# A change to a kernel

A Trainium2 kernel in raw Bass. Each change is traced through the code before it is run; then its result is given, and at the end why.

## The inputs

From the reference program:

~~~python
D_MODEL = 1024
BATCH = 1
SEQ = 512
DEPTH = 2
DEC_BATCH = 8
DEC_SEQ = 1
PAST_LEN = 1024
PAGE_SIZE = 128
N_HEADS = 16
HEAD_DIM = D_MODEL // N_HEADS
N_KV_HEADS = 4
GROUP = N_HEADS // N_KV_HEADS
ROPE_FRACTION = 4
ROPE_THETA = 500000.0
N_IDX_HEADS = 8
IDX_DIM = 64
TOPK_MAX = 256
D_FF = 2816
CONV_W = 3
Q_BLOCK = 128
N_MIXERS = 2
N_A_LAYERS = (DEPTH + 1) // 2
N_B_LAYERS = DEPTH // 2
EPS = 1e-6
FORGET_BIAS_MEAN = 4.0
QKV_COLS = (N_HEADS + 2 * N_KV_HEADS) * HEAD_DIM
IN_A_COLS = QKV_COLS + N_IDX_HEADS * IDX_DIM + IDX_DIM + N_IDX_HEADS
IN_B_COLS = QKV_COLS + N_HEADS
A_SPLITS = (N_HEADS * HEAD_DIM, (N_HEADS + N_KV_HEADS) * HEAD_DIM, QKV_COLS,
            QKV_COLS + N_IDX_HEADS * IDX_DIM, QKV_COLS + N_IDX_HEADS * IDX_DIM + IDX_DIM)
B_SPLITS = (N_HEADS * HEAD_DIM, (N_HEADS + N_KV_HEADS) * HEAD_DIM, QKV_COLS)
kernel_name = 'hybrid_dsa_fox_convffn_adaln_step'
~~~

The reference program's inputs, by name, type and shape:

~~~text
x_prompt: float32 [1, 512, 1024]
x_sample: float32 [8, 1, 1024]
cache_k_a: float32 [1, 80, 128, 4, 64]
cache_v_a: float32 [1, 80, 128, 4, 64]
cache_kidx_a: float32 [1, 80, 128, 64]
cache_k_b: float32 [1, 80, 128, 4, 64]
cache_v_b: float32 [1, 80, 128, 4, 64]
cache_logf_b: float32 [1, 80, 128, 16]
state_conv: float32 [2, 8, 2, 2816]
page_table: int32 [8, 8]
c_prompt: float32 [1, 1024]
c_sample: float32 [8, 1024]
w_ada: float32 [2, 1024, 6144]
b_ada: float32 [2, 6144]
g_mix: float32 [2, 1024]
g_ffn: float32 [2, 1024]
w_in_a: float32 [1, 1024, 2120]
w_o_a: float32 [1, 1024, 1024]
w_in_b: float32 [1, 1024, 1552]
b_f: float32 [1, 16]
w_o_b: float32 [1, 1024, 1024]
w_up: float32 [2, 1024, 5632]
conv_w: float32 [2, 3, 2816]
conv_b: float32 [2, 2816]
w_down: float32 [2, 2816, 1024]
g_final: float32 [1024]
~~~

## The kernel

This version passes the check below. Parts that the changes do not touch are left out, as marked.

~~~python
from contextlib import ExitStack
import numpy as np
import concourse.bass as bass
from concourse import mybir
F32 = mybir.dt.float32
F32R = mybir.dt.float32r
I32 = mybir.dt.int32
ALU = mybir.AluOpType
ACT = mybir.ActivationFunctionType
AX = mybir.AxisListType
ds = bass.ds
P = 128
D = 1024
SEQ = 512
NS = 8
TOK = SEQ + NS
HT = TOK // 2
KC = D // P
NH, NKV, HD = 16, 4, 64
GR = NH // NKV
NIH = 8
PAST, PAGE = 1024, 128
# ... lines 23 to 40 left out
PC = 256
R = 4
HK = 4
# ... lines 44 to 53 left out
K_ROT = K_HG + NKV
K_COS = K_ROT + 128
K_SIN = K_COS + TOK
K_TRI = K_SIN + TOK
K_CAU = K_TRI + 896
K_N = K_CAU + 512
def lane(b):
# ... lines 61 to 74 stand in the diff
            ("up0h", [(s, W) for s in (1, 2)], 1),
            ("ada1h", [(s, W) for s in (3, 0)], 1),
            ("up0", [(s, W) for s in (1, 2, 1, 2)], 5),
            ("ada1", [(s, W) for s in (3, 0, 3, 0)], 5),
            ("dn0", [(s, W) for s in (1, 2, 3, 0, 1, 2)], 2),
            ("head1", [(s, W) for s in (3, 0)], 1),
            ("fg1", [(1, W)], 1),
            ("logf", [(2, W * NS)], 1),
            ("q1", [(3, W)], 4),
            ("K1", [(s, W) for s in (0, 1, 2, 3)], 1),
            ("V1", [(s, W) for s in (0, 1, 2, 3)], 1),
# ... lines 86 to 124 left out
def used(sec, i, j, h=1):
    return half_no(sec, i, j, h) + 3
# ... lines 127 to 130 left out
def build(nc, I, O):
    with ExitStack() as ctx:
# ... lines 133 to 135 left out
        def S(name):
            if name not in sems:
                sems[name] = ctx.enter_context(nc.semaphore(name))
            return sems[name]
        ps = ctx.enter_context(nc.psum_tensor("ps", [P, 8, 512], F32))
        def pair(p, rows=P, lo=0):
            return ps[lo:lo + rows, 2 * p:2 * p + 2, 0:HT]
        const = sb("const", [P, K_N])
        ident = const[:, K_ID:K_ID + P]
        swap = const[:, K_ROT:K_ROT + P]
# ... lines 146 to 169 left out
        sq = sb("sq", [P, 2, TOK])
        rt = sb("rt", [P, TOK])
# ... lines 172 to 178 left out
        at = [0]
        def part(n, reset=None):
# ... lines 181 to 198 left out
        OT = part(KC * TOK).rearrange("p (k t) -> p k t", k=KC)
# ... lines 200 to 207 left out
        scs = part(PAST + 1)
# ... lines 209 to 223 left out
        iwbd = part(NS)
        Rsb = fm.rearrange("p b t -> p (b t)")[0:64, 0:PAST + 1]
        raw2 = part(2 * TOK, work0).rearrange("p (b t) -> p b t", b=2)
# ... lines 227 to 242 left out
        at[0] = A_N - KC * TOK
# ... lines 244 to 261 left out
        def v520(a):
            return a.rearrange("p (a t) -> p a t", a=2)
# ... lines 264 to 270 left out
        def slot_free(sp, sec, i, j):
            s, before, _ = fill(sec, i, j)
            sp.wait_ge(S(f"ring_free{s}"), before)
# ... lines 274 to 311 left out
        def load_panel(sp, sec, i, j, w, k0, nk, c0, cols=PC):
            s = slot_free(sp, sec, i, j)
            src = w.rearrange("(k p) c -> p k c", p=P)[:, k0:k0 + nk, ds(c0, cols)]
            sp.dma_start(panel_view(s, cols)[:, 0:nk, :], src).then_inc(S(f"ring_full{s}"), 16)
        def load_x(eng, t):
            eng.dma_start(xload[:, t, :], I["x_prompt"][0][t * P:t * P + P, :]).then_inc(S(f"in_x{t}"), 16)
        def load_ada(sp, sec, i, j, n):
            load_panel(sp, sec, i, j, I["w_ada"][n // (NADA // 2)], 0, KC, n % (NADA // 2) * PC)
# ... lines 320 to 330 left out
        def _(sp):
            sp.dma_start(const[:, 0:K_ROT], I["const"][:, 0:K_ROT]).then_inc(S("in_vec"), 16)
            sp.dma_start(cload[0:1, :], I["c_prompt"]).then_inc(S("in_vec"), 16)
            sp.dma_start(cload[1:CC, :], I["c_sample"]).then_inc(S("in_vec"), 16)
            sp.dma_start(vrow[0:DEPTH * NADA, :], I["b_ada"].rearrange("l (m p) -> (l m) p", p=P)).then_inc(S("in_vec"), 16)
            for n, g in enumerate(("g_mix", "g_ffn")):
                sp.dma_start(vrow2[16 * n:16 * n + 16, :], I[g].rearrange("l (m p) -> (l m) p", p=P)).then_inc(S("in_vec"), 16)
            sp.dma_start(vrow2[32:40, :], I["g_final"].rearrange("(m p) -> m p", p=P)).then_inc(S("in_vec"), 16)
            for t in range(2):
                load_x(sp, t)
            for x in range(8):
                load_panel(sp, "ada0a", x // 4, x % 4, I["w_ada"][0], 0, KC, x * PC)
                if x == 3:
                    sp.dma_start(const[:, K_ROT:K_N], I["const"][:, K_ROT:K_N]).then_inc(S("in_const"), 16)
            wa = I["w_in_a"][0]
# ... lines 346 to 361 stand in the diff
                    load_panel(sp, f"up{l}h", 0, j, I["w_up"][l], 0, KC, j * FF)
                if l == 0:
                    for j in range(2):
                        load_ada(sp, "ada1h", 0, j, NUP + j)
                with sp.Fori(0, 5) as i:
                    for j in range(4):
                        load_panel(sp, f"up{l}", i, j, I["w_up"][l], 0, KC, (i * 2 + (1 + j // 2)) * PC + (j % 2) * FF)
                        if l == 0 and j % 2 == 1:
                            for x in range(j - 1, j + 1):
                                load_panel(sp, "ada1", i, x, I["w_ada"][1], 0, KC, (i * 4 + (NUP + 2 + x - NADA // 2)) * PC)
                with sp.Fori(0, 2) as i:
                    for j in range(6):
                        load_panel(sp, f"dn{l}", i, j, I["w_down"][l], *GROUPS[j // 2], (i * 2 + j % 2) * PC)
        def split_high(act, sec, i, j, h, nk=HK, cols=PC):
            s, _, full = fill(sec, i, j)
            if h == 0:
                act.wait_ge(S(full_name(sec, s)), full)
            act.wait_ge(S("w_used"), half_no(sec, i, j, h) + 1)
            act.activation(wH[:, h, 0:nk, 0:cols], panel_view(s)[:, HK * h:HK * h + nk, 0:cols], ACT.Copy).then_inc(S("w_hi"), 1)
        def split_low(eng, sec, i, j, h, nk=HK, cols=PC, sem="w_lo"):
            s, _, _ = fill(sec, i, j)
            eng.wait_ge(S("w_hi"), half_no(sec, i, j, h) + 1)
            eng.tensor_tensor(wL[:, h, 0:nk, 0:cols], panel_view(s)[:, HK * h:HK * h + nk, 0:cols],
                              wH[:, h, 0:nk, 0:cols].bitcast(F32), ALU.subtract).then_inc(S(sem), 1)
        def half_ready(pe, sec, i, j, h):
            s, _, _ = fill(sec, i, j)
            pe.wait_ge(S("w_lo"), half_no(sec, i, j, h) + 1)
            if h == 1:
                pe.sem_inc(S(f"ring_free{s}"), 1)
        def mm_tile(pe, h, t, p, k0, nk, first, last, wait=None):
            for kc in range(nk):
                if wait is not None:
# ... lines 394 to 400 left out
        def mm_half(pe, h, pairs, k0, nk, first, last, wait=None, mid=None):
            for t, p in enumerate(pairs):
                ins = mm_tile(pe, h, t, p, k0, nk, first, last, wait if t == 0 else None)
                if t == 0 and mid is not None:
                    ins.then_inc(S(mid), 1)
            ins.then_inc(S("w_used"), 1)
        def mm_panel(pe, sec, i, j, pairs, wait=None):
            for h in range(2):
                half_ready(pe, sec, i, j, h)
                mm_half(pe, h, pairs, HK * h, HK, h == 0, h == 1, wait)
        def ada_panel(pe, sec, i, j, bank):
            s = panel_ready(pe, sec, i, j)
            for kc in range(KC):
                q = 32 * (kc % 4)
                ins = pe.matmul(ps[q:q + 32, bank, 0:PC], cT[:, kc, :], panel_view(s)[:, kc, :], start=(kc < 4), stop=(kc >= 4))
            panel_used(ins, s)
        early_rows = kmore[:, 0:2 * PC].rearrange("p (b c) -> p b c", b=2)
        early_taps = rt[:, 0:FC * NS].rearrange("p (k c) -> p k c", k=FC)
        def ada_turn(pe, n, x, bank, rows=sq):
            pe.wait_ge(S("ad_row"), n + 1)
            for m in range(2):
                c = CC * m
                ins = pe.matmul(ps[:, bank, c:c + CC], rows[:, x % 2, m * P:m * P + P], const[:, K_SUM:K_SUM + CC], start=True, stop=True)
            ins.then_inc(S("ad_turn"), 1)
        def ada_row(act, sec, i, j, x, bank, rows=sq):
            s, before, _ = fill(sec, i, j)
            act.wait_ge(S(f"ring_free{s}"), before + 1)
            act.activation(rows[:, x % 2, 0:PC], ps[:, bank, 0:PC], ACT.Copy).then_inc(S("ad_row"), 1)
        def ada_result(act, n, bank):
            act.wait_ge(S("ad_turn"), n + 1)
            for m in range(2):
                mt, c = n * 2 + m, CC * m
                ins = act.activation(ada[:, ds(mt, 1), :].rearrange("p o c -> p (o c)"), ps[:, bank, c:c + CC], ACT.Identity,
                                     bias=badaT[:, ds(mt, 1)])
            ins.then_inc(S("ad_out"), 1)
# ... lines 436 to 442 left out
        def act_ada(act, sec, panels, n0):
            per = len(RING[sec][0])
            for x in range(panels + 1):
                if x < panels:
                    if x >= 2:
                        act.wait_ge(S("ad_turn"), n0 + x - 1)
# ... lines 449 to 463 left out
        def pe_row(pe, n, kc):
            pe.wait_ge(S("rms_sq"), n * KC + kc + 1)
            add_rows(pe, sq[:, kc % 2, :], kc == 0, kc == KC - 1).then_inc(S("rms_sum"), 1)
# ... lines 467 to 487 left out
        def act_root(act, n):
            act.activation(scrap2[0:1, :], epsc[0:1, :], ACT.Sqrt)
            act.wait_ge(S("rms_sum"), summed(n, KC - 1))
            act.activation(v520(rt[:, :]), pair(0), ACT.Sqrt, bias=epsc[:, 0:1], scale=1.0 / D).then_inc(S("rms_rt"), 1)
        def dve_rms(dve, n):
# ... lines 493 to 496 left out
            dve.reciprocal(rt[:, :], rt[:, :]).then_inc(S("rms_ri"), 1)
            dve.wait_ge(S("rms_ri"), n + 1)
        def normed(eng, n, kc):
            eng.tensor_tensor(hT[:, kc, :], xT[:, kc, :], rt[:, :], ALU.mult).then_inc(S("rms_t"), 1)
        def act_mod(act, n, shift):
            for kc in range(KC + 1):
# ... lines 503 to 508 left out
                if kc >= 1:
                    act.wait_ge(S("rms_v"), n * KC + kc)
                    act.wait_ge(S("rms_s"), n * KC + kc)
                    act.activation(hH[:, kc - 1, :], hT[:, kc - 1, :], ACT.Copy).then_inc(S("rms_hi"), 1)
        def pool_rms(pool, n):
            for kc in range(1, KC - 2):
                pool.wait_ge(S("rms_sq"), n * KC + kc + 1)
                pool.tensor_tensor(rt[:, :], rt[:, :], sq[:, kc % 2, :], ALU.add).then_inc(S("rms_acc"), 1)
                pool.wait_ge(S("rms_acc"), 5 * (n - 1) + kc)
        def pool_mod(pool, n, shift):
            pool.wait_ge(S("rms_mod"), n + 1)
            for kc in range(KC):
# ... lines 521 to 523 left out
                pool.tensor_tensor(hs, hs, shift[:, kc, 1:CC], ALU.add).then_inc(S("rms_s"), 1)
        def dve_gain(dve, n, scale, gain):
            dve.scalar_tensor_tensor(out=modA[:, :, :], in0=scale, scalar=1.0, in1=gain.unsqueeze(2).to_broadcast([P, KC, CC]),
                                     op0=ALU.add, op1=ALU.mult).then_inc(S("rms_mod"), 1)
# ... lines 528 to 556 left out
        def pe_fdots(pe):
# ... lines 558 to 564 left out
            pe.sem_inc(S(f"ring_free{s}"), 1)
# ... lines 566 to 592 left out
        def act_gate(act):
            z, e = zf.rearrange("p (t h) -> p t h", t=5), zg.rearrange("p (t h) -> p t h", t=5)
            act.wait_ge(S("gate_pe"), 1)
            act.activation(v520(fgraw), pair(3), ACT.Copy).then_inc(S("fg_raw"), 1)
# ... lines 597 to 602 left out
        def act_cum(act):
            act.wait_ge(S("gate_pe"), 4)
            for g in range(NKV):
                act.activation(kaug[HD:HD + NH, g, 0:SEQ], ps[HD:HD + NH, 0, :], ACT.Copy, scale=const[HD:HD + NH, K_HG + g:K_HG + g + 1])
            act.wait_ge(S("gate_pe"), 3)
            for c in range(2):
                ins = act.activation(by_token(lfT)[:, 4 * c:4 * c + 4, :], ps[:, 4 + c, :].rearrange("p (n k) -> p n k", n=4), ACT.Copy)
            ins.then_inc(S("lf_past"), 1)
        def dve_gate(dve):
# ... lines 612 to 619 left out
            dve.tensor_tensor(zf[0:NS, QT * NH:5 * NH], ps[0:NS, 5, QT * NH:5 * NH], bfb[0:NS, :], ALU.add).then_inc(S("gate_dve"), 1)
# ... lines 621 to 623 left out
            dve.tensor_tensor(lgx[0:NS, :].rearrange("p (b h) -> p b h", h=NH), const[0:NS, K_E16:K_E16 + P].rearrange("p (b h) -> p b h", h=NH),
                              lf[0:NS, QT, :].unsqueeze(1).to_broadcast([NS, NS, NH]), ALU.mult).then_inc(S("gate_dve"), 1)
            dve.wait_ge(S("gate_pe"), 4)
            dve.tensor_copy(ckS[HD:HD + NH, :], ps[HD:HD + NH, 0, :]).then_inc(S("gate_dve"), 1)
        def dve_cum(dve):
# ... lines 629 to 632 left out
            dve.tensor_reduce(lfT[:, PAST:PAST + 1], ps[:, 1, P:P + NS], AX.X, ALU.add).then_inc(S("lf_past"), 1)
# ... lines 634 to 636 left out
        def pe_head(pe, l):
            tag, sec = f"hd{l}", f"head{l}"
            T = TILES[l]
            for t in range(len(T) + 2):
                if t < len(T) and T[t][1] == 0:
                    if t:
                        pe.wait_ge(S(f"{tag}_raw"), t)
                    pairs = [u % 2 for u in range(t, t + tiles_in(l, T[t][0]))]
# ... lines 645 to 681 left out
        def act_head(act, l):
            tag = f"hd{l}"
            T = TILES[l]
            def tok_major(t):
# ... lines 686 to 690 left out
                act.activation(new[0:NS, c0:c0 + rows], ps[0:NS, 7, 0:rows], ACT.Copy).then_inc(S(f"{tag}_tok"), 1)
# ... lines 692 to 696 left out
            for t in range(len(T) + 2):
                if t < len(T):
# ... lines 699 to 702 left out
                    act.wait_ge(S("w_used"), used(sec, 0, pn))
# ... lines 704 to 712 left out
                    act.activation(v520(raw[0:rows, t % 3, :]), pair(t % 2, rows), ACT.Copy).then_inc(S(f"{tag}_raw"), 1)
# ... lines 714 to 736 left out
        def dve_head(dve, l):
            tag = f"hd{l}"
            T = TILES[l]
            ch = Chain(dve)
            for t in range(len(T)):
# ... lines 742 to 761 left out
                dve.tensor_tensor(out, sq[0:rows, 0, :], sq[0:rows, 1, :], ALU.add).then_inc(S(f"{tag}_fm"), 1)
# ... lines 763 to 774 left out
        def pool_head(pool, l):
            tag = f"hd{l}"
            T = TILES[l]
            for t in range(len(T)):
# ... lines 779 to 787 left out
                    in_turn(pool, pool.tensor_copy(kaug[0:HD, 2 * t + 1, :], src[HD:P, :]))
                    ins = pool.tensor_copy(knT[:, t, :], src[:, SEQ:TOK])
                else:
                    in_turn(pool, pool.tensor_copy(ikT[0:HD, :], src[0:HD, :]))
                    ins = pool.tensor_copy(ikT[HD:P, :], src[0:HD, :])
# ... lines 793 to 798 stand in the diff
                s = 1 + b // 4
                pe.wait_ge(S(full_name("kidx", s)), fill("kidx", 0, b // 4)[2])
                pe.wait_ge(S("sk_evac"), b + 1)
                for n in range(NPG // 2):
                    c = b % 4 * NPG * HD + n * P
                    ins = pe.transpose(ps[:, 4, n * P:n * P + P], ring[:, s, c:c + P], ident)
                ins.then_inc(S("sk_turn"), 1)
                if b % 4 == 3:
                    pe.wait_ge(S("sk_turn"), b + 1)
                    pe.sem_inc(S(f"ring_free{s}"), 1)
            def dots(b):
                if b == 0:
                    pe.wait_ge(S("sk_qz"), 1)
                pe.wait_ge(S("sk_evac"), b + 2)
                for e in range(2):
                    lo = HD * e
# ... lines 815 to 820 stand in the diff
                if u >= 1:
                    pe.wait_ge(S("sc_relu"), u)
                for o in range(2):
                    lo = HD * o
                    ins = pe.matmul(ps[:, o, 0:w], iqN[lo:lo + HD, hp, qt * P:qt * P + P], ikT[lo:lo + HD, 0:w], start=True, stop=True)
# ... lines 826 to 866 stand in the diff
                    act.wait_ge(S("stores"), 16 * STORES[0])
# ... lines 868 to 873 stand in the diff
                if u >= 2:
                    act.wait_ge(S("sc_acc"), 2 * u - 2)
# ... lines 876 to 887 stand in the diff
            for e in range(2):
# ... lines 889 to 900 stand in the diff
                for o in range(2):
                    ins = pool.tensor_copy(diag[HD * e:HD * e + HD, :, o:NIH:2],
                                           iqN[HD * o:HD * o + HD, :, SEQ:TOK].rearrange("p h b -> p b h"))
# ... lines 904 to 909 stand in the diff
                              ikws[0:NS, HD:72].unsqueeze(1).to_broadcast([NS, NS, NIH]), ALU.mult).then_inc(S("sk_iwx"), 1)
            for u in range(3 * NIH):
                qt, h = u // NIH + 1, u % NIH
                w = (qt + 1) * P
                dve.wait_ge(S("sc_relu"), u // 2 + 1)
                iw, x = ikw[:, qt, HD + h:HD + h + 1], relu[:, u // 2 % 2, u % 2, 0:w]
                if h == 0:
                    ins = dve.tensor_scalar(sc[:, qt - 1, 0:w], x, iw, None, ALU.mult)
                else:
                    ins = dve.scalar_tensor_tensor(out=sc[:, qt - 1, 0:w], in0=x, scalar=iw, in1=sc[:, qt - 1, 0:w], op0=ALU.mult, op1=ALU.add)
                ins.then_inc(S("sc_acc"), 1)
                dve.wait_ge(S("sc_acc"), u + 1)
                if h == NIH - 1:
                    ch.link(dve.tensor_tensor(sc[:, qt - 1, 0:w], sc[:, qt - 1, 0:w], const[:, K_CAU + SEQ - w:K_CAU + SEQ], ALU.add))
        def dve_topk(dve):
            ch = Chain(dve)
            dve.tensor_copy(maskP[:, 0, 0:P], const[:, K_CAU + SEQ - P:K_CAU + SEQ])
            for qt in range(1, QT):
# ... lines 928 to 930 left out
                    ch.link(dve.max(m8, scores))
                    ch.link(dve.match_replace(scores, m8, scores, TAKEN))
                dve.tensor_scalar(maskP[:, qt, 0:w], sc[:, qt - 1, 0:w], 0.5 * TAKEN, NEG, ALU.is_gt, ALU.mult)
        KB_BANKS = (0, 1, 2, 3, 6, 7)
# ... lines 935 to 949 stand in the diff
                if t == 1:
# ... lines 951 to 961 stand in the diff
            return ins
        def pe_busy(pe, bank, n):
            for _ in range(n):
                pe.matmul(ps[:, bank, 0:PC], wH[:, 0, 0, 0:P], wH[:, 0, 1, :], start=True, stop=True)
        def pe_keys(pe, l, m):
            s = panel_ready(pe, f"K{l}", 0, m // 4)
            pe.wait_ge(S("sp_ka"), m + 1 + 16 * l)
            pe_busy(pe, 2 * QPAIR + m % 2, 4)
            pe_turn(pe, pages_view(s, PC), m % 4, 2 * QPAIR + m % 2).then_inc(S("sp_kat"), 1)
# ... lines 971 to 975 left out
        def pe_units(pe, l, g, n, nxt):
            K = HD + NH
            pe.wait_ge(S("at_q"), n * 2 + 3)
            for u in range(NU + 5):
                if u < NU:
                    qt, hh = u // GR, u % GR
                    w = (qt + 1) * P
                    if u >= 2:
                        pe.wait_ge(S("at_sm"), n * NU + (u - 1))
                    pe.matmul(ps[:, u % 2, 0:w], qst[0:K, hh, qt * P:qt * P + P],
                              kaug[0:K, ds(g, 1), 0:w].rearrange("p o t -> p (o t)"), start=True, stop=True).then_inc(S("at_s"), 1)
                v = u - 2
                if 0 <= v < NU:
                    qt = v // GR
                    pe.wait_ge(S("at_p"), n * NU + (v + 1))
                    if v >= 2:
                        pe.wait_ge(S("at_pt"), n * NU + (v - 1))
# ... lines 993 to 996 left out
                if 0 <= v < NU:
                    qt, hh = v // GR, v % GR
                    pe.wait_ge(S("at_pt"), n * NU + (v + 1))
                    if hh == 0 and qt >= 1:
                        pe.wait_ge(S("at_on"), n * QT + qt)
                    for kb in range(qt + 1):
                        ins = pe.matmul(ps[:, 4, hh * HD:hh * HD + HD], PT[:, v % 2, kb * P:kb * P + P],
                                        Vt[:, kb, ds(g * HD, HD)], start=(kb == 0), stop=(kb == qt))
                    ins.then_inc(S("at_o"), 1)
                v = u - 5
                if 0 <= v < NU and v % GR == GR - 1:
                    qt = v // GR
                    pe.wait_ge(S("at_on"), n * QT + (qt + 1))
                    pe.wait_ge(S("at_ot"), n * QT + (qt + 1))
# ... lines 1011 to 1030 stand in the diff
        def act_raw(act, l, i, n, t):
            if t == 0:
                act.wait_ge(S("at_mm"), n + 1)
            else:
# ... lines 1035 to 1043 stand in the diff
            copy(qst[0:HD, 2 * t, :], raw2[0:HD, t, :])
            copy(qst[0:HD, 2 * t + 1, :], raw2[HD:P, t, :]).then_inc(S("at_q"), 1)
        def act_attn(act, l):
            n0 = l * NKV
            def to_place(n):
                if l == 0:
                    act.wait_ge(S("at_rope"), n * 2 + 1)
# ... lines 1051 to 1057 stand in the diff
                        act.wait_ge(S("at_nm"), n * NU + (u + 1))
                        if u >= 2:
                            act.wait_ge(S("at_tr"), n * NU + (u - 1))
                        act.activation(Pr[:, u % 2, 0:w], Sm[:, u % 2, 0:w], ACT.Exp, bias=nm[:, u:u + 1],
                                       accum_out=lsum[:, u:u + 1]).then_inc(S("at_p"), 1)
                    v = u - 2
                    if 0 <= v:
                        w = (v // GR + 1) * P
                        act.wait_ge(S("at_tr"), n * NU + (v + 1))
# ... lines 1067 to 1073 stand in the diff
                            act_raw(act, l, nxt, n + 1, u // 15)
# ... lines 1075 to 1102 stand in the diff
                    dve.wait_ge(S("at_raw"), n * 2 + 2)
                to_qst(dve, dve.tensor_copy, l, n, 1)
            def outputs(g, n, qt):
                dve.wait_ge(S("at_o"), n * NU + (qt * GR + GR))
                dve.reciprocal(rl[:, qt * GR:qt * GR + GR], lsum[:, qt * GR:qt * GR + GR]).then_inc(S("at_rl"), 1)
                dve.wait_ge(S("at_rl"), n * QT + (qt + 1))
                dve.tensor_tensor(On[:, qt % 2, :].rearrange("p (h d) -> p h d", h=GR),
                                  ps[:, 4, 0:PC].rearrange("p (h d) -> p h d", h=GR),
                                  rl[:, qt * GR:qt * GR + GR].unsqueeze(2).to_broadcast([P, GR, HD]), ALU.mult)\
# ... lines 1112 to 1116 left out
            def units(g, n, nxt):
                for u in range(NU + 4):
                    if u >= GR + 3 and (u - 4) % GR == GR - 1:
                        qt = (u - 4) // GR
                        outputs(g, n, qt)
                    if u < NU:
                        qt, hh = u // GR, u % GR
                        w = (qt + 1) * P
                        mask = maskP[:, qt, 0:w] if l == 0 else const[:, K_CAU + SEQ - w:K_CAU + SEQ]
                        dve.wait_ge(S("at_s"), n * NU + (u + 2))
                        if u >= 2:
                            dve.wait_ge(S("at_p"), n * NU + (u - 1))
                        settle(dve)
                        dve.tensor_tensor_reduce(Sm[:, u % 2, 0:w], ps[:, u % 2, 0:w], mask, SCALE, -3e38, ALU.add, ALU.max, mx[:, u:u + 1])\
                            .then_inc(S("at_sm"), 1)
                        dve.wait_ge(S("at_sm"), n * NU + (u + 1))
                        if l == 0:
                            dve.tensor_scalar(nm[:, u:u + 1], mx[:, u:u + 1], -1.0, None, ALU.mult).then_inc(S("at_nm"), 1)
                        else:
                            c = cq[:, qt, ds(g * GR + hh, 1)]
                            dve.tensor_tensor(mx[:, u:u + 1], mx[:, u:u + 1], c, ALU.add).then_inc(S("at_mc"), 1)
                            dve.wait_ge(S("at_mc"), g * NU + (u + 1))
                            dve.tensor_tensor(nm[:, u:u + 1], c, mx[:, u:u + 1], ALU.subtract).then_inc(S("at_nm"), 1)
                    if l == 0 and u < NU:
                        dve.wait_ge(S("tk_step"), n * NU + (u + 1))
                        settle(dve, 1)
                        if u % 2 == 0:
                            dve.max(small[0:NS, 0:8], scs[0:NS, :]).then_inc(S("tk_step"), 1)
                        else:
                            dve.match_replace(scs[0:NS, :], small[0:NS, 0:8], scs[0:NS, :], TAKEN).then_inc(S("tk_step"), 1)
# ... lines 1147 to 1162 stand in the diff
            with dve.Fori(0, NKV - 1) as g:
                units(g, g + n0, g + 1)
            units(NKV - 1, n0 + NKV - 1, None)
            if l == 0:
                assert 4 * NU == 2 * NSEL_S // 8
                dve.wait_ge(S("tk_step"), 1 + 4 * NU)
                dve.tensor_scalar(scs[0:NS, :], scs[0:NS, :], 0.5 * TAKEN, NEG, ALU.is_gt, ALU.mult)
        def pool_attn(pool, l):
# ... lines 1171 to 1173 left out
            for g in range(NKV):
                n, half = g + l * NKV, 64 * (g % 2)
                pool.wait_ge(S("at_q"), n * 2 + 2 + 1)
                for hh in range(GR):
                    for s in range(2):
                        ins = pool.tensor_copy(Qz[half:half + 64, g // 2, 4 * s:4 * s + 4, 16 * s + g * GR + hh],
# ... lines 1180 to 1190 stand in the diff
            for c in range(2):
                if l == 0:
                    pe.matmul(ps[:, 4 + c, :], const[0:NS, K_E16:K_E16 + P], by_token(biasS)[0:NS, 4 * c:4 * c + 4, :], start=True, stop=False)
                else:
                    pe.matmul(ps[:, 4 + c, :], ident, by_token(biasS)[:, 4 * c:4 * c + 4, :], start=True, stop=False)
# ... lines 1196 to 1220 left out
            for n in range(4):
                half, s = n // 2, n % 2
# ... lines 1223 to 1250 left out
            pe.matmul(ps[:, 7, :], zeros, const[:, 0:512], start=False, stop=True).then_inc(S("sp_ov"), 1)
# ... lines 1252 to 1259 left out
        def act_samp(act, l):
# ... lines 1261 to 1269 left out
            act.activation(PTs[:, 0:4, :].rearrange("p j c -> p (j c)"), ps[:, 0, :], ACT.Copy).then_inc(S("sp_pts"), 1)
            act.wait_ge(S("sp_ptr"), 2 + 2 * l)
            act.activation(pnT[0:NS, :], ps[0:NS, 2, 0:P], ACT.Copy).then_inc(S("sp_pts"), 1)
            for h in range(2):
                act.activation(hH[:, HK * h:HK * h + HK, 0:SEQ], OT[:, HK * h:HK * h + HK, 0:SEQ], ACT.Copy).then_inc(S("o_hi"), 1)
# ... lines 1275 to 1282 left out
        def o_low(dve, l, n, cols):
            k = slice(0, KC) if n == 2 else slice(HK * n, HK * n + HK)
            dve.wait_ge(S("o_hi"), 3 * l + n + 1)
            dve.tensor_tensor(hL[:, k, cols], OT[:, k, cols], hH[:, k, cols].bitcast(F32), ALU.subtract).then_inc(S("o_lo"), 1)
        def dve_samp(dve, l):
# ... lines 1288 to 1296 left out
            dve.tensor_scalar(ssm[:, 2:3], ssm[:, 1:2], -SCALE, None, ALU.mult).then_inc(S("sp_nm"), 1)
            dve.wait_ge(S("sp_e"), 2 + 2 * l)
            dve.tensor_scalar(pnx, diag16, ssm[:, 4:5], None, ALU.mult).then_inc(S("sp_pb"), 1)
# ... lines 1300 to 1335 left out
        def act_out(act, l):
            act.activation(hH[:, :, SEQ:TOK], OT[:, :, SEQ:TOK], ACT.Copy).then_inc(S("o_hi"), 1)
# ... lines 1338 to 1340 left out
        def dve_out(dve, l):
            ch = Chain(dve)
            o_low(dve, l, 2, slice(SEQ, TOK))
            for j in range(5):
# ... lines 1345 to 1347 left out
                if j >= 1:
                    for m in (2 * j - 2, 2 * j - 1):
                        if m == KC - 2:
                            dve.wait_ge(S("o_mid"), l + 1)
                        else:
                            dve.wait_ge(S("w_used"), used(f"o{l}", 0, j - 1))
                        residual(dve, ch.link, l, 2, m, m % 4).then_inc(S(f"o{l}_res"), 1)
                        dve.wait_ge(S(f"o{l}_res"), m + 1)
        def pe_up(pe, l):
            tag = f"up{l}"
            def two(sec, i, q, k, wait=None):
                pe.wait_ge(S("up_afree"), k * 2 + (l * FC + 2))
                if l == 0:
                    pe.wait_ge(S("ad_out"), k * 2 + NUP)
# ... lines 1362 to 1376 left out
                mm_tile(pe, 1, 1, 3, HK, HK, False, True).then_inc(S("w_used"), 1)
# ... lines 1378 to 1390 left out
        def act_up(act, l):
            tag = f"up{l}"
            def out(f, t):
# ... lines 1394 to 1397 left out
                act.activation(v520(aS[:, t, 2:2 + TOK]), pair(2 * t), ACT.Copy).then_inc(S("up_afree"), 1)
# ... lines 1399 to 1480 left out
        def pe_down(pe, l):
            tag = f"dn{l}"
            for i in range(2):
                for n in range(len(GROUPS)):
                    for q in range(2):
# ... lines 1486 to 1489 left out
                        for h, nk in halves_of(n):
# ... lines 1491 to 1493 left out
                            mm_half(pe, h, (2 * q, 2 * q + 1), HK * h, nk, n == 0 and h == 0, n == 2 and h == 1,
                                    mid="dn_mid" if (i, n, q, h) == (1, 2, 1, 1) else None)
# ... lines 1496 to 1556 left out
        def _(pe):
# ... lines 1558 to 1613 left out
            for n in range(FIN_GROUPS):
                t, half = n // 2, n % 2
# ... lines 1616 to 1625 left out
        def _(act):
# ... lines 1627 to 1693 left out
            for n in range(FIN_GROUPS):
                t, half = n // 2, n % 2
# ... lines 1696 to 1799 left out
def _constants():
# ... lines 1801 to 1803 left out
    half = HD // 4 // 2
# ... lines 1805 to 1843 left out
def kernel(**inputs):
# ... lines 1845 to 1847 left out
    arrays, I, O = {}, {}, {}
    def give(name, a):
        a = np.ascontiguousarray(a)
        arrays[f"in_{name}"] = a
        I[name] = nc.dram_tensor(f"in_{name}", a.shape, mybir.dt.from_np(a.dtype), kind="ExternalInput").ap()
# ... lines 1853 to 1857 left out
    const, hsel = _constants()
# ... lines 1859 to 1865 left out
~~~

## The check

Each version is built for the chip and then run in the instruction-level simulator with its race detector on. The run must end, and the outputs must be finite and agree with the reference within bounds. A version can fail by a data race, a semaphore race, a deadlock, NaN or inf, wrong values, a read of memory that it has not written, or a refusal by the build. The simulator fills memory that was never written with NaN and refuses most reads of bytes that still belong to an earlier tile. The race detector takes semaphore waits and drains, with what follows from them, as order. Queue order serves between TensorE's matmuls and transposes, except in the row-tile case below; on another engine it does not order a compute instruction's write after an earlier compute instruction's read, whatever the distance. It also counts as data races, when nothing orders them, two engines on one PSUM bank and 32-partition quadrant, reads included; two matmuls from different row tiles of one tiling mode into one bank and quadrant; and two Pool instructions in which different Q7 cores both read or both write the same 16 partitions, the cores being counted from each operand's start partition. A wait on an engine's compute instruction covers its earlier compute instructions. Most reads of SBUF or PSUM bytes last written under another tensor's name are refused, padding included.

## Change 1, to the kernel above

~~~diff
--- before.py
+++ after.py
@@ -61,14 +61,15 @@
     return 2 * (b % 4) + b // 4
 def row_sample(p):
     return 4 * (p // 16 % 2) + p // 32
-NSC = 18
+NPL = 6
+NSC = 3 * NPL
 NUP = 8 + NSC
 W = 16
 SECTIONS = [("ada0a", [(s, W) for s in (0, 1, 2, 3)], 2),
             ("head0", [(s, W) for s in (0, 1, 2, 3, 0)], 1),
             ("kidx", [(s, W * NS // 2) for s in (1, 2)], 1),
-            ("ada0b", [(s, W) for s in ((3, 0, 1, 3, 0) + (2, 1, 3, 0) * 4)[:NSC]], 1),
-            ("q0", [(3, W)], 4),
+            ("q0", [(s, W) for s in (3, 0, 3, 0)], 1),
+            ("ada0b", [(3, W)] * NPL, 3),
             ("K0", [(s, W) for s in (1, 2, 0, 3)], 1),
             ("V0", [(s, W) for s in (1, 2, 0, 3)], 1),
             ("o0", [(s, W) for s in (1, 2, 0, 3)], 1),
@@ -346,16 +347,19 @@
             IQ0, IK0 = QKV, QKV + NIH * HD
             for j, (c0, cols) in enumerate(((NH * HD, PC), (NH * HD + PC, PC), (IK0, 72), (IQ0, PC), (IQ0 + PC, PC))):
                 load_panel(sp, "head0", 0, j, wa, 0, KC, c0, cols)
+            for j in range(4):
+                load_panel(sp, "q0", 0, j, wa, 0, KC, j * PC)
             for x in range(NSC):
-                load_ada(sp, "ada0b", 0, x, 8 + x)
+                load_ada(sp, "ada0b", x // NPL, x % NPL, 8 + x)
             for l in range(DEPTH):
                 w_in = wa if l == 0 else I["w_in_b"][0]
                 if l == 1:
                     for j in range(2):
                         load_panel(sp, "head1", 0, j, w_in, 0, KC, NH * HD + j * PC)
                     load_panel(sp, "fg1", 0, 0, w_in, 0, KC, QKV - NH, 2 * NH)
-                with sp.Fori(0, NKV) as i:
-                    load_panel(sp, f"q{l}", i, 0, w_in, 0, KC, i * PC)
+                if l == 1:
+                    with sp.Fori(0, NKV) as i:
+                        load_panel(sp, "q1", i, 0, w_in, 0, KC, i * PC)
                 for j in range(4):
                     load_panel(sp, f"o{l}", 0, j, I[f"w_o_{'ab'[l]}"][0], 0, KC, j * PC)
                 for j in range(2):
@@ -793,6 +797,8 @@
                 ins.then_inc(S(f"{tag}_cp"), 1)
                 pool.wait_ge(S(f"{tag}_cp"), upto(copied, l, t))
         NPAIR = 3 * NIH // 2
+        FIRST_Q = {u: (2 * (u - 1), 2 * (u - 1) + 1) for u in (1, 2, 3, 4)}
+        FIRST_Q.update({u: (2 * (u - 2), 2 * (u - 2) + 1) for u in (6, 7, 8, 9)})
         SAMPLE_OPS = [("turn", 0)] + [op for b in range(NS - 1) for op in (("turn", b + 1), ("dots", b))] + [("dots", NS - 1)]
         def pe_score(pe):
             def turn(b):
@@ -815,6 +821,9 @@
                     ins = pe.matmul(ps[0:64, 6 + e, :], iqz[lo:lo + HD, 64 * b:64 * b + 64], ikb[lo:lo + HD, b % 2, :],
                                     start=(b == 0), stop=(b == NS - 1))
                 ins.then_inc(S("sk_dots"), 1)
+            def queries(j, h, pairs):
+                half_ready(pe, "q0", 0, j, h)
+                mm_half(pe, h, pairs, HK * h, HK, h == 0, h == 1, mid="at_mm" if h else None)
             for u in range(NPAIR):
                 qt, hp = u // 4 + 1, u % 4
                 w = (qt + 1) * P
@@ -826,41 +835,31 @@
                 ins.then_inc(S("sc_dot"), 1)
                 op, b = SAMPLE_OPS[u]
                 (turn if op == "turn" else dots)(b)
-                if u % 3 == 2:
-                    pe_panel(pe, u // 3)
+                for part in FIRST_Q.get(u, ()):
+                    pe_qpart(pe, "q0", 0, 0, part, 1)
             for op, b in SAMPLE_OPS[NPAIR:]:
                 (turn if op == "turn" else dots)(b)
-            pe_panel(pe, NPAIR // 3)
             pe.wait_ge(S("sc_relu"), NPAIR)
             pe.wait_ge(S("sk_iwx"), 1)
             pe.transpose(ps[0:64, 0, 0:NS], iwx[0:NS, :], ident[0:NS, 0:NS]).then_inc(S("sk_iwt"), 1)
             for b in range(NS):
                 ins = pe.matmul(ps[0:64, 1, 0:1], iqz[0:HD, 64 * b:64 * b + 64], ikT[0:HD, SEQ + b:SEQ + b + 1], start=(b == 0), stop=(b == NS - 1))
             ins.then_inc(S("sk_new"), 1)
-            pe_panel(pe, NPAIR // 3 + 1)
+            pe.wait_ge(S("at_raw"), 2)
+            pe.wait_ge(S("sk_evac"), NS + 1)
+            queries(1, 0, (1, 2))
             pe.wait_ge(S("sk_rs"), 3)
             pe.wait_ge(S("sk_iwbd"), 1)
             for c in range(2):
                 pe.matmul(ps[0:NS, c, :], iwbd[0:64, :], Rsb[:, c * 512:c * 512 + 512], start=True, stop=True)
-            pe.matmul(ps[0:NS, 4, 16:17], iwbd[0:64, :], Rsb[:, PAST:PAST + 1], start=True, stop=True).then_inc(S("sk_score"), 1)
-            for x in range(NPAIR // 3 + 2, NSC + 1):
-                pe_panel(pe, x)
-        def pe_panel(pe, x):
-            n0 = 8
-            if x < NSC:
-                ada_panel(pe, "ada0b", 0, x, 2 + x % 2)
-            if x >= 1:
-                if x >= 2:
-                    pe.wait_ge(S("ad_out"), n0 + x - 1)
-                ada_turn(pe, n0 + x - 1, x - 1, 5)
-        def act_panel(act, x):
-            n0 = 8
-            if x < NSC:
-                if x >= 2:
-                    act.wait_ge(S("ad_turn"), n0 + x - 1)
-                ada_row(act, "ada0b", 0, x, x, 2 + x % 2)
-            if x >= 1:
-                ada_result(act, n0 + x - 1, 5)
+            pe.matmul(ps[0:NS, 6, 16:17], iwbd[0:64, :], Rsb[:, PAST:PAST + 1], start=True, stop=True).then_inc(S("sk_score"), 1)
+            queries(1, 1, (1, 2))
+            pe.wait_ge(S("sk_scs"), 2)
+            for h in range(2):
+                queries(2, h, (3, 0))
+            pe.wait_ge(S("at_raw"), 4)
+            for h in range(2):
+                queries(3, h, (1, 2))
         def act_score(act):
             def keys(b):
                 if b == 0:
@@ -868,6 +867,12 @@
                 act.wait_ge(S("sk_turn"), b + 1)
                 act.wait_ge(S("sk_dots"), b + 1)
                 act.activation(ikb[:, b % 2, :], ps[:, 4, :], ACT.Copy).then_inc(S("sk_evac"), 1)
+            def query(j, t, p):
+                if t == 0:
+                    act.wait_ge(S("at_mm"), j + 1)
+                else:
+                    act.wait_ge(S("w_used"), used("q0", 0, j))
+                act.activation(v520(q_raw(2 * j + t) if j else sq[:, t, :]), pair(p), ACT.Copy).then_inc(S("at_raw"), 1)
             for u in range(NPAIR):
                 w = (u // 4 + 2) * P
                 act.wait_ge(S("sc_dot"), u + 1)
@@ -876,12 +881,15 @@
                 act.activation(relu[:, u % 2, :, 0:w], ps[:, 0:2, 0:w], ACT.Relu).then_inc(S("sc_relu"), 1)
                 if SAMPLE_OPS[u][0] == "turn":
                     keys(SAMPLE_OPS[u][1])
-                if u % 3 == 2:
-                    act_panel(act, u // 3)
+                if u < 2:
+                    split_high(act, "q0", 0, 0, u)
+                if u in (5, 10):
+                    query(0, u // 10, 1)
+                if u in (8, 11):
+                    split_high(act, "q0", 0, 1, u // 11)
             for op, b in SAMPLE_OPS[NPAIR:]:
                 if op == "turn":
                     keys(b)
-            act_panel(act, NPAIR // 3)
             act.wait_ge(S("sk_iwt"), 1)
             act.activation(iwbd[0:64, :], ps[0:64, 0, 0:NS], ACT.Copy).then_inc(S("sk_iwbd"), 1)
             act.wait_ge(S("sk_dots"), 2 + NS)
@@ -889,12 +897,19 @@
                 act.activation(by_token(Rsb)[:, e:NPG:2, :], ps[0:64, 6 + e, :].rearrange("p (n k) -> p n k", n=4), ACT.Relu).then_inc(S("sk_rs"), 1)
             act.wait_ge(S("sk_new"), 1)
             act.activation(Rsb[:, PAST:PAST + 1], ps[0:64, 1, 0:1], ACT.Relu).then_inc(S("sk_rs"), 1)
-            act_panel(act, NPAIR // 3 + 1)
+            split_high(act, "q0", 0, 2, 0)
             act.wait_ge(S("sk_score"), 1)
             act.activation(scs[0:NS, 0:PAST].rearrange("p (a c) -> p a c", a=2), ps[0:NS, 0:2, :], ACT.Copy).then_inc(S("sk_scs"), 1)
-            act.activation(scs[0:NS, PAST:PAST + 1], ps[0:NS, 4, 16:17], ACT.Copy).then_inc(S("sk_scs"), 1)
-            for x in range(NPAIR // 3 + 2, NSC + 1):
-                act_panel(act, x)
+            act.activation(scs[0:NS, PAST:PAST + 1], ps[0:NS, 6, 16:17], ACT.Copy).then_inc(S("sk_scs"), 1)
+            split_high(act, "q0", 0, 2, 1)
+            for t in range(2):
+                query(1, t, 1 + t)
+            act.wait_ge(S("sc_acc"), 6 * NIH // 2)
+            for h in range(2):
+                split_high(act, "q0", 0, 3, h)
+            for j in (2, 3):
+                for t in range(2):
+                    query(j, t, (3, 0)[t] if j == 2 else 1 + t)
         def pool_score(pool):
             diag = iqz.rearrange("p (b x) -> p b x", x=64 + NIH)
             for e in range(2):
@@ -904,6 +919,10 @@
                     if (e, o) != (1, 1):
                         in_turn(pool, ins)
             ins.then_inc(S("sk_qz"), 1)
+            pool.wait_ge(S("sk_qz"), 1)
+            for j in range(4):
+                for h in range(2):
+                    split_low(pool, "q0", 0, j, h)
         def dve_score(dve):
             ch = Chain(dve)
             dve.tensor_tensor(iwx[0:NS, :].rearrange("p (b h) -> p b h", h=NIH), const[0:NS, K_E8:K_E8 + 64].rearrange("p (b h) -> p b h", h=NIH),
@@ -935,15 +954,19 @@
         NU = QT * GR
         QPARTS = {3: (0, 1), 4: (2, 3), 5: (4, 5), 6: (6, 7), 9: (8,), 10: (9,), 11: (10, 11), 12: (12,), 13: (13,), 14: (14, 15)}
         QPAIR = 3
-        def pe_qpart(pe, sec, i, n, part):
+        def q_raw(t):
+            return OT[:, ds(t, 1), :].rearrange("p o t -> p (o t)")
+        def pe_qpart(pe, sec, i, n, part, pair_no=3):
             t, h, kc = part // 8, part // HK % 2, part % HK
-            if h + kc == 0:
+            if h + kc == 0 and sec == "q1":
                 pe.wait_ge(S("at_pair"), n * 2 + (t + 1))
+            elif part == 8:
+                pe.wait_ge(S("at_raw"), 1)
             if t == 0 and kc == 0:
                 half_ready(pe, sec, i, 0, h)
             for m, (w, mov) in enumerate(((wH, hH), (wH, hL), (wL, hH))):
                 for half in range(2):
-                    ins = pe.matmul(ps[:, 2 * QPAIR + half, 0:HT], w[:, h, kc, t * P:t * P + P],
+                    ins = pe.matmul(ps[:, 2 * pair_no + half, 0:HT], w[:, h, kc, t * P:t * P + P],
                                     mov[:, HK * h + kc, half * HT:half * HT + HT],
                                     start=(h + kc + m == 0), stop=(h == 1 and kc == HK - 1 and m == 2))
             if kc == HK - 1:
@@ -951,11 +974,37 @@
                     ins.then_inc(S("w_used"), 1)
                 elif h == 1:
                     ins.then_inc(S("at_mm"), 1)
-        def pe_qrot(pe, n, t):
-            pe.wait_ge(S("at_raw"), n * 2 + (t + 1))
+        def q_source(g, t):
+            return q_raw(g * 2 + t) if g is not None else sq[:, t, :]
+        def pe_qrot(pe, g, n, t):
+            pe.wait_ge(S("at_pair"), n * 2 + (t + 1))
             for half in range(2):
-                ins = pe.matmul(ps[:, 2 * QPAIR + half, 0:HT], swap, raw2[:, t, half * HT:half * HT + HT], start=True, stop=True)
+                ins = pe.matmul(ps[:, 2 * QPAIR + half, 0:HT], swap, q_source(g, t)[:, half * HT:half * HT + HT], start=True, stop=True)
             ins.then_inc(S("at_rot"), 1)
+        PANEL_AT = (0, 3, 6, 10, 13, 17)
+        ROTATE_AT = (8, 15)
+        def pe_hosted(pe, g, n, u):
+            x = g * NPL + 8
+            if u in PANEL_AT:
+                j = PANEL_AT.index(u)
+                if j == 3:
+                    pe.wait_ge(S("at_pair"), n * 2 + 4)
+                if j == 5:
+                    pe.wait_ge(S("at_pair"), n * 2 + 5)
+                ada_panel(pe, "ada0b", g, j, 7)
+            if u - 1 in PANEL_AT:
+                j = PANEL_AT.index(u - 1)
+                pe.wait_ge(S("ad_out"), x + j)
+                ada_turn(pe, x + j, j, 6)
+            if u in ROTATE_AT:
+                pe.wait_ge(S("ad_out"), x + (3, 5)[u // 15])
+                pe_qrot(pe, g + 1, n + 1, u // 15)
+        def act_hosted(act, g, u):
+            if u in PANEL_AT:
+                j = PANEL_AT.index(u)
+                ada_row(act, "ada0b", g, j, j, 7)
+            if u - 1 in PANEL_AT:
+                ada_result(act, g * NPL + (8 + PANEL_AT.index(u - 1)), 6)
         def pe_turn(pe, pages, c, bank):
             for n in range(4):
                 ins = pe.transpose(ps[:, bank, n * P:n * P + P], turned_keys(pages, c)[:, n, :], ident)
@@ -1011,20 +1060,21 @@
                     for t in range(2):
                         ins = pe.transpose(ps[:, 5, t * P:t * P + P], On[:, qt % 2, t * P:t * P + P], ident)
                     ins.then_inc(S("at_otr"), 1)
-                if nxt is not None:
+                if nxt is not None and l == 0:
+                    pe_hosted(pe, g, n, u)
+                elif nxt is not None:
                     for part in QPARTS.get(u, ()):
-                        pe_qpart(pe, f"q{l}", nxt, n + 1, part)
-                    if l == 0 and u in (8, 16):
-                        pe_qrot(pe, n + 1, u // 16)
+                        pe_qpart(pe, "q1", nxt, n + 1, part)
                 elif u < NU:
                     pe_keys(pe, l, u)
         def pe_attn(pe, l):
             n0 = l * NKV
             for t in range(2):
-                for part in range(8):
-                    pe_qpart(pe, f"q{l}", 0, n0, 8 * t + part)
                 if l == 0:
-                    pe_qrot(pe, n0, t)
+                    pe_qrot(pe, None, n0, t)
+                else:
+                    for part in range(8):
+                        pe_qpart(pe, "q1", 0, n0, 8 * t + part)
             with pe.Fori(0, NKV - 1) as g:
                 pe_units(pe, l, g, g + n0, g + 1)
             pe_units(pe, l, NKV - 1, n0 + NKV - 1, None)
@@ -1035,9 +1085,8 @@
                 act.wait_ge(S("w_used"), used(f"q{l}", i, 0))
             act.wait_ge(S("at_q"), n * 2 + 1)
             act.activation(v520(raw2[:, t, :]), pair(QPAIR), ACT.Copy).then_inc(S("at_raw"), 1)
-            if l == 1:
-                act.wait_ge(S("at_raw"), n * 2 + (t + 1))
-                act.sem_inc(S("at_pair"), 1)
+            act.wait_ge(S("at_raw"), n * 2 + (t + 1))
+            act.sem_inc(S("at_pair"), 1)
         def to_qst(eng, copy, l, n, t):
             eng.wait_ge(S("at_s"), n * NU + 1)
             eng.wait_ge(S("at_qall"), n + 1)
@@ -1051,7 +1100,7 @@
                 else:
                     act.wait_ge(S("at_raw"), n * 2 + 1)
                 to_qst(act, lambda out, x: act.activation(out, x, ACT.Copy), l, n, 0)
-            def units(n, nxt):
+            def units(g, n, nxt):
                 for u in range(NU + 2):
                     if u < NU:
                         w = (u // GR + 1) * P
@@ -1067,7 +1116,9 @@
                         if v >= 2:
                             act.wait_ge(S("at_o"), n * NU + (v - 1))
                         act.activation(PT[:, v % 2, 0:w], ps[:, 2 + v % 2, 0:w], ACT.Copy).then_inc(S("at_pt"), 1)
-                    if nxt is not None:
+                    if nxt is not None and l == 0:
+                        act_hosted(act, g, u)
+                    elif nxt is not None:
                         if u < 2:
                             split_high(act, f"q{l}", nxt, 0, u)
                         if u in (7, 15):
@@ -1075,28 +1126,29 @@
                     elif 1 <= u <= NU:
                         act_keys(act, l, u - 1)
                 if nxt is not None:
+                    if l == 0:
+                        act_hosted(act, g, NU + 2)
                     to_place(n + 1)
+            if l == 1:
+                act_cum(act)
+                for t in range(2):
+                    act_raw(act, l, 0, n0, t)
+            to_place(n0)
             if l == 0:
-                for h in range(2):
-                    split_high(act, "q0", 0, 0, h)
-            else:
-                act_cum(act)
-            for t in range(2):
-                act_raw(act, l, 0, n0, t)
-            to_place(n0)
+                act.wait_ge(S("at_rope"), 2)
             with act.Fori(0, NKV - 1) as g:
-                units(g + n0, g + 1)
-            units(n0 + NKV - 1, None)
+                units(g, g + n0, g + 1)
+            units(NKV - 1, n0 + NKV - 1, None)
         def dve_attn(dve, l):
             n0 = l * NKV
-            def rope(n, t):
-                dve.wait_ge(S("at_raw"), n * 2 + (t + 1))
-                dve.tensor_tensor(sq[:, 0, :], raw2[:, t, :], const[:, K_COS:K_COS + TOK], ALU.mult).then_inc(S("at_rp"), 1)
+            def rope(g, n, t):
+                dve.wait_ge(S("at_q"), n * 2 + 1)
+                dve.tensor_tensor(raw2[:, t, :], q_source(g, t), const[:, K_COS:K_COS + TOK], ALU.mult).then_inc(S("at_rp"), 1)
                 dve.wait_ge(S("at_rot"), n * 2 + (t + 1))
-                dve.tensor_tensor(v520(sq[:, 1, :]), pair(QPAIR), v520(const[:, K_SIN:K_SIN + TOK]), ALU.mult).then_inc(S("at_pair"), 1)
+                dve.tensor_tensor(v520(rt[:, :]), pair(QPAIR), v520(const[:, K_SIN:K_SIN + TOK]), ALU.mult).then_inc(S("at_pair"), 1)
                 dve.wait_ge(S("at_rp"), n * 2 + (t + 1))
                 dve.wait_ge(S("at_pair"), n * 2 + (t + 2))
-                dve.tensor_tensor(raw2[:, t, :], sq[:, 0, :], sq[:, 1, :], ALU.add).then_inc(S("at_rope"), 1)
+                dve.tensor_tensor(raw2[:, t, :], raw2[:, t, :], rt[:, :], ALU.add).then_inc(S("at_rope"), 1)
                 dve.wait_ge(S("at_rope"), n * 2 + (t + 1))
             def to_place(n):
                 if l == 1:
@@ -1147,16 +1199,14 @@
                     if u >= 2 * GR + 3 and (u - 4) % GR == GR - 1:
                         turned_outputs(g, n, (u - 4) // GR - 1)
                     if nxt is not None:
-                        if l == 0 and u in (9, 17):
-                            rope(n + 1, u // 17)
+                        if l == 0 and u in (9, 16):
+                            rope(nxt, n + 1, u // 16)
                         if u == 17:
                             to_place(n + 1)
                 turned_outputs(g, n, QT - 1)
             if l == 0:
-                for h in range(2):
-                    split_low(dve, "q0", 0, 0, h)
                 for t in range(2):
-                    rope(n0, t)
+                    rope(None, n0, t)
             else:
                 dve_cum(dve)
             to_place(n0)
@@ -1180,11 +1230,11 @@
                                                qst[0:HD, hh, SEQ + 4 * s:SEQ + 4 * s + 4])
                 ins.then_inc(S("at_qall"), 1)
                 pool.wait_ge(S("at_qall"), n + 2)
-                if g + 1 < NKV:
+                if l == 1 and g + 1 < NKV:
                     for h in range(2):
                         split_low(pool, f"q{l}", g + 1, 0, h)
             gather(pool, f"K{l}", 0, 3, K, 3)
-            pool.wait_ge(S("w_used"), used(f"q{l}", 3, 0))
+            pool.wait_ge(S("w_used"), used("q0", 0, 3) if l == 0 else used("q1", 3, 0))
             for x in range(4):
                 gather_rows(pool, late_keys(x).rearrange("p j c -> p (j c)"), K, 4 + x).then_inc(S(f"late_k{x}"), 16)
         def pe_samp(pe, l):
~~~

### Trace

1. The hunks in order.
 - SECTIONS: `q0` becomes four panels in slots 3,0,3,0 before `ada0b`, and `ada0b` becomes 3×6 panels in slot 3.
 - SP: `q0` loads before the 18 `load_ada`; only `q1` keeps its loop.
 - `pe_score`/`act_score`: ada panels leave, and q0 matmuls enter on pairs 1, 2, 3, 0. The last score column moves from bank 4 to bank 6.
 - `pool_score`: eight `split_low`.
 - `pe_qpart`: `pair_no`, and new waits by section.
 - `pe_qrot`: waits on `at_pair` in place of `at_raw`, and reads `sq` or OT tiles.
 - `pe_hosted`/`act_hosted`: ada work on banks 7 and 6 inside units of layer 0.
 - `rope`: uses `raw2` and `rt`; its `at_raw` wait goes and an `at_q` wait comes.
 - `act_raw`, `pe_attn`, `act_attn`, `pool_attn`: follow suit.

2. Ring. Slot 3 runs head0, q0 panels 1 and 3, eighteen ada0b, then K0. Load index `x // NPL, x % NPL` and consumer index `(g, j)` name the same fills for g=0..2, j=0..5. Could the Pool wait for a slot it must itself release? `gather(pool, f"K{l}", 0, 3, K, 3)` stands after the group loop and after all eight splits, and slot 3 is freed by PE's `ada_panel`. The other K0 gathers are in left-out lines. No printed cycle.

3. Panel 0 in the score loop. FIRST_Q gives parts 0..7 at u=1..4 and 8..15 at u=6..9, on banks 2,3. Part 7 raises `at_mm`; ACT at u=5 copies pair 1 to `sq[:,0]`, making `at_raw` 1. Part 8 at PE u=6 has `pe.wait_ge(S("at_raw"), 1)`. ACT u=10 waits for both halves used, which PE finished at u=9, and makes `at_raw` 2. Splits of panel 1 at ACT u=8 and u=11 need parts 11 and 15, issued at u=7 and u=9. The trips meet.

4. Panel 1 on pairs 1 and 2 (banks 2..5). Bank 4 still holds index keys: `pe.wait_ge(S("sk_evac"), NS + 1)` is 9; `dots(b)` needs b+2, so keys(7) gives exactly 9. Pair 1 is closed by `at_raw` 2. `split_high(act, "q0", 0, 2, 0)` needs only queries(1,0), issued before PE waits on `sk_rs`. No cycle.

5. The bank-6 score column: ACT's reads of 6 and 7 into `Rsb` precede `sk_rs` 3, which PE awaits. Then `sk_scs` 2 precedes panel 2 on pairs 3 and 0, so banks 0, 1 and 6 are read out. Panel 3 on pairs 1, 2 follows `at_raw` 4. Those reuses are covered.

6. Panel 2's evacuation. ACT issues `split_high` for panel 3 first, then `query(2,0,3)`, which reads banks 6,7 and brings `at_raw` to 5, then `query(2,1,0)` on banks 0,1, `at_raw` 6. PE's panel 3 needs only those splits, so it can finish while query(2,0) is still reading.

7. After queries(3), `pe_attn` for layer 0 calls `pe_qrot(pe, None, n0, 0)`. Its output is `ps[:, 2 * QPAIR + half, 0:HT]` with QPAIR=3, so banks 6 and 7, all four quadrants: the banks of query(2,0). Is there a wait for `at_raw` 5? PE's last is `at_raw` 4, and `pe_qrot` has only `pe.wait_ge(S("at_pair"), n * 2 + (t + 1))`, value 1. The old `at_raw` wait is removed.

8. What does `at_pair` 1 mean? Layer 0's printed increments come from `rope`, whose check `at_pair >= n * 2 + (t + 2)` after its own increment shows a seed of 1. Layer 0 never calls `act_raw`. The seed's line is left out. The diff adds none after query(2,0). In the old kernel this pair was last read by the `Rsb` copies, which PE awaited through `sk_rs`, so the seed had no need to follow any later ACT read. On the printed lines, ACT's read of banks 6,7 and PE's write have no order. The Trainium skill's PSUM page says two engines on one bank and quadrant collide, with no arbitration.

9. Could DVE supply the order? Its last printed score wait is `sc_relu` 12, the ACT instruction of u=11, far before query(2,0). The next printed link, `at_q` 3 in `pe_units`, comes after the rotation. It does protect banks 0,1 and 2..5, because ACT's placement follows all queries.

10. First rope: DVE reads `sq` before `at_rot`. `sc_relu` 12 follows the u=5 and u=10 copies on ACT, so both tiles of `sq` are written. `raw2` is written before it is read; aliasing with the work region rests on left-out lines. The sum also stays on DVE, with `at_rp` and `at_pair` waits before it.

11. Hosted ada, g=0. PE panel j=0 at u=0 to bank 7, row by ACT, turn at u=1 to bank 6. At u=8 `ad_out` is x+3, results j=0..2. The rotation takes 6,7; DVE u=9 reads them, making `at_pair` n·2+4, awaited at j=3 (u=10). At u=15 `ad_out` x+5; rope at DVE u=16 gives n·2+5, awaited at u=17. ACT's final result is `act_hosted(act, g, NU + 2)`, u-1=17. PE needs no later ACT trip at any of these.

12. `sq` as ada rows: ACT awaits `at_rope` 2 before units; later parities are freed by the `ad_turn` waits in `ada_result`. OT: group g writes tiles 2g, 2g+1, while raw tiles 2(g+1), 2(g+1)+1 are being read. Disjoint.

13. Counts in layer 1: `at_raw` reaches 8, `at_mm` 4 and `at_pair` 9 after layer 0, which fit `n*2` with n0=4.

14. Ranking. The deadlock traces close. The exposed place is the first rotation's write to banks 6,7 beside ACT's query(2,0) read, ordered by no printed line. The forecast is a data race on PSUM.

Verdict before the run: it fails with a data race (chance of passing: 36 in 100).

### Result

The version passed the check. It also gave the right result on a Trainium2 chip.

## Why change 1 passed

A near version failed with a data race:

~~~text
RaceCondition: Serialization hazard (Pool instruction with Q7 core 0 reading SBUF partitions 64-79 then Pool instruction with Q7 core 4 reading SBUF partitions 64-79): the earlier instruction is Pool instruction #45 and engine Pool is only synchronized with Pool instructions through #44 when the current instruction issues; two Q7 cores both reading, or both writing, the same 16 SBUF partitions at the same time can corrupt data and hang the Pool engine (seen on trn2 hardware). Make the Pool engine wait for the earlier instruction's completion before it issues the current one.
Earlier instruction:
[cut]
~~~

From that version to this one:

~~~diff
--- before.py
+++ after.py
@@ -920,4 +920,5 @@
                         in_turn(pool, ins)
             ins.then_inc(S("sk_qz"), 1)
+            pool.wait_ge(S("sk_qz"), 1)
             for j in range(4):
                 for h in range(2):
~~~

The place most easily broken is the start of the new Pool splits. In `pool_score` the last `tensor_copy`, at `(e, o) == (1, 1)`, reads `iqN[HD * o:HD * o + HD, ...]` from partition 64, so Q7 core 0 reads partitions 64-79. It is the one copy of the four that `in_turn` skips; it only raises `sk_qz`. The next Pool instruction is now `split_low(pool, "q0", 0, 0, 0)`, whose operands start at partition 0, so core 4 reads partitions 64-79.

Its own wait, `w_hi`, is raised by ACT and says nothing about that copy. The added `pool.wait_ge(S("sk_qz"), 1)` makes Pool wait for the copy to complete. The near version lacks only that line. Its message names this pattern: core 0, then core 4, on partitions 64-79, with Pool synchronized through #44 and the earlier instruction #45. The text of both instructions is cut; the later one is likely the first split.

The rule comes from the message, with cores counted from each operand's start partition. The Trainium skill's GPSIMD page agrees that consecutive Pool instructions are no barrier between cores. The eight splits all start at partition 0, so each core keeps its own partitions among them.

The trace in hindsight. No step visited Pool's new neighbours. Step 1 wrote "`pool_score`: eight `split_low`" and left out the added wait, and no later step set the last start-64 copy beside the first start-0 split. The check's text names the Q7 rule, and `if (e, o) != (1, 1)` shows the unsynchronized copy, so both hazard and closure were readable.

Step 2 erred in a detail: with slots 3,0,3,0 it is `q0` panels 0 and 2, in the zero-based numbers of the later steps, that use slot 3, while 1 and 3 use slot 0; its conclusion does not rest on this. Steps 7 to 9 are right about the printed lines, but the forecast that step 14 built on them went wrong. It took `query(2, 0, 3)` on banks 6 and 7 to be unordered with the first `pe_qrot`. Step 7 itself quotes the gate, `at_pair` at 1, and step 8 found that its first increment is not among the printed ones. From the old kernel's needs step 8 inferred that the seed need not follow the query, which proves nothing. The detector counts such a bank conflict and the run passed, so the passing version does not have this fault there; the printed lines do not show what supplies the order.

To carry over. When work is added to Pool after copies that start at another partition, compare the start partitions of neighbouring Pool instructions and look for a wait on the last one's completion, especially where a chaining helper skips the last copy.
